# A change to a kernel

A Trainium2 kernel in raw Bass. Each change is traced through the code before it is run; then its result is given, and at the end why.

## The inputs

From the reference program:

~~~python
D_MODEL = 1024
BATCH = 1
SEQ = 256
DEPTH = 2
D_FF = 2816
N_NORMS = 6
EPS = 1e-6
HEAD_DIM = 64
CONV_CH = 512
CONV_K = 31
SWA_HQ = 8
SWA_HKV = 2
SWA_G = SWA_HQ // SWA_HKV
WINDOW = 128
BLK = 128
FOX_H = 16
AB_IN = 2 * CONV_CH + SWA_HQ * HEAD_DIM + 2 * SWA_HKV * HEAD_DIM
AB_OUT = CONV_CH + SWA_HQ * HEAD_DIM
FOX_IN = 3 * FOX_H * HEAD_DIM + FOX_H
FOX_OUT = FOX_H * HEAD_DIM
NEG = -1e30
CHUNK = 64
N_A_LAYERS = DEPTH // 2
N_B_LAYERS = DEPTH - N_A_LAYERS
A_HEADS = 8
A_DQK = D_MODEL // 16
A_DV = D_MODEL // 8
A_QK = A_HEADS * A_DQK
A_V = A_HEADS * A_DV
A_IN = 2 * A_QK + 2 * A_V + 2 * A_HEADS
B_HEADS = 16
B_DH = D_MODEL // B_HEADS
B_DIM = B_HEADS * B_DH
LEFT_CHUNKS = 8
BAND = (LEFT_CHUNKS + 1) * CHUNK
MAX_REL = 256
N_REL = 2 * MAX_REL + 1
D_FF_2 = -(-8 * D_MODEL // (3 * 256)) * 256
NEG_INIT = -1e30
_drawn_inputs = setup_inputs
def setup_inputs(seed=0):
    out = dict(first_inputs(seed))
    for name, value in second_inputs(seed + 1).items():
        if name != "x":
            out[name + "_2"] = value
    return out
def setup_inputs(seed=0):
    import zlib
    import numpy as np
    out = dict(_drawn_inputs(seed))
    spreads = {}
    factors = {'a_g_head_2': 4.106, 'b_rel_bias_2': 8.0, 'kv_norm_g_2': 5.711}
    for name, (base, spread) in spreads.items():
        noise = np.random.default_rng([zlib.crc32(name.encode()), seed]).standard_normal(out[name].shape)
        drawn = base * np.exp(spread * noise) if base else spread * noise
        out[name] = __import__('jax').numpy.asarray(drawn.astype(out[name].dtype))
    for name, factor in factors.items():
        out[name] = (out[name] * factor).astype(out[name].dtype)
    return out
~~~

## The kernel

This version passes the check below. Parts that the changes do not touch are left out, as marked.

~~~python
import itertools
from contextlib import ExitStack
import concourse.bass as bass
from concourse import mybir
F32 = mybir.dt.float32
F32R = mybir.dt.float32r
BF16 = mybir.dt.bfloat16
ALU = mybir.AluOpType
ACT = mybir.ActivationFunctionType
AX_X = mybir.AxisListType.X
P = 128
S = 256
T = S // P
D = 1024
KB = D // P
# ... lines 16 to 19 left out
RING = 3
CH = 512
CB = CH // P
TAPS = 31
# ... lines 24 to 44 left out
O_BLOCK = {SWA: 4, FOX: 0, REL: 0}
# ... lines 46 to 50 left out
PHASES = 4
TURNS = 8
PE_CB = 3
# ... lines 54 to 129 left out
        at = steps.index(s) + 1
# ... lines 131 to 148 left out
def program(nc, A, out):
# ... lines 150 to 154 left out
    with ExitStack() as ctx:
        def sb(name, shape, dt=F32):
            return ctx.enter_context(nc.sbuf_tensor(name, shape, dt))
        def sem(name):
            return ctx.enter_context(nc.semaphore(name))
# ... lines 160 to 166 left out
        xt_hi, xt_lo = xt[:, :, 0:S], xt[:, :, S:2 * S]
# ... lines 168 to 170 left out
        rstd = sb("rstd", [P, T])
# ... lines 172 to 183 left out
        r_row = sb("r_row", [P, S])
        ident = sb("ident", [P, P])
# ... lines 186 to 199 left out
        kt = sb("kt", [P, 8, S])
        dist = kt[:, 0:2, :].rearrange("p a b -> p (a b)")[:, 0:3 * P]
# ... lines 202 to 206 left out
        a_pad = sb("a_pad", [P, TAPS - 1 + S])
        xn_blocks = xn[:, :, :].rearrange("p t n -> p (t n)").rearrange("p (b n) -> p b n", n=S)
        a_late = xn_blocks[:, 0:PE_CB, :]
        acc_odd = xn_blocks[:, 3, :]
        acc = xn_blocks[:, 4:8, :]
        a_phases = mx[:, :, :].rearrange("p a b -> p (a b)")[:, 0:PE_CB * 4 * (TAPS - 1 + S)]\
# ... lines 213 to 218 stand in the diff
        o_gate = mx[:, 0:8, :].rearrange("p a b -> p (a b)").rearrange("p (t n) -> p t n", t=T)
        og_gain = kt[:, 4:8, :].rearrange("p a b -> p (a b)")
        zw = sb("zw", [P, KB, 32])
        by_32 = sb("by_32", [P, 32])
# ... lines 223 to 249 left out
        ps = ctx.enter_context(nc.psum_tensor("ps", [P, 8, 512], F32))
# ... lines 251 to 262 left out
        piece_used = sem("piece_used")
# ... lines 264 to 314 left out
        by_32_made = sem("by_32_made")
        lf_step = sem("lf_step")
        conv_turned = sem("conv_turned")
        a_made = sem("a_made")
        a_turned = sem("a_turned")
# ... lines 320 to 330 stand in the diff
        centered = sem("centered")
        squared = sem("squared")
        var_made = sem("var_made")
        conv_rstd = sem("conv_rstd")
        conv_normed = sem("conv_normed")
# ... lines 336 to 389 left out
        def chunks_before(s):
            return sum(1 for x in steps[:steps.index(s)] if x["kind"] == "proj")
        def out_half(s, n):
            return (n // 2) ^ (s["mixer"] == SWA)
        def evacuated(n):
            chunks = [x["scaled"] for x in steps if x["kind"] == "proj"][:n]
            of = chunks[-1]
            return (proj_scaled if of else proj_read), sum(1 for c in chunks if c == of)
        r_by = lambda n: r_row[:, :].unsqueeze(1).to_broadcast([P, n, S])
# ... lines 399 to 404 stand in the diff
                return 6
            return 4 * (s["slot"] % 2)
        Z_BANK, SUMS_BANK = 2, 7
        def bank_reader(s):
            n = [x["chunk"] for x in steps if x["kind"] == "proj" and x["n"] and x["slot"] == s["slot"] - 1]
# ... lines 410 to 499 left out
        def _(pool):
# ... lines 501 to 515 left out
            const(nc.gpsimd.memset(ident[:, :], 0.0))
            select(ident[:, :], [[-1, P]], 0, 1, 1.0)
# ... lines 518 to 532 left out
            def weigh(m):
                piece = [s["piece"] for s in steps if s["kind"] == "mix" and s["mixer"] == m][0] + 1
                raw_piece, hi_piece, lo_piece = (v[piece % RING] for v in (raw, w_hi, w_lo))
                for u in range(PAIRS[m]):
                    h, pr = 2 * (PAIR0[m] + u), prob[u % 3]
                    pool.wait_ge(rmass_made, RMASS0[m] + u + 1)
                    for q in range(T):
                        cols = slice(P * q, P * q + P * (q + 1))
# ... lines 541 to 544 left out
                    if 2 <= u < 6:
                        part = slice(512 * (u - 2), 512 * (u - 1))
# ... lines 547 to 560 left out
            for cols, base in ((slice(0, P), 0), (slice(P, 3 * P), P)):
# ... lines 562 to 577 left out
            pool.dma_start(conv_rows[0:TAPS, :], A["conv_w"][0]).then_inc(small_landed, 16)
            for n, name in enumerate(("conv_b", "conv_ln_g", "conv_ln_b")):
                pool.dma_start(conv_rows[TAPS + n:TAPS + n + 1, :], A[name]).then_inc(small_landed, 16)
            pool.dma_start(sinks[:, :], spread(A["swa_sinks"][0])).then_inc(small_landed, 16)
            pool.wait_ge(consts_made, N_CONST)
            late = A["conv_w"][0][:, (CB - PE_CB) * P:CH]
            for n in range(PHASES):
                turns = len(range(n, TAPS, PHASES))
                by_group = conv_phases[0:turns, :].rearrange("q (g s c) -> q g s c", s=PHASES, c=32)
                pool.dma_start(by_group[:, :, n, :], late[n:TAPS:PHASES, :].rearrange("q (g c) -> q g c", c=32))\
                    .then_inc(small_landed, 16)
            gate_columns(FOX)
            for u, s in enumerate(gained):
                if u + 2 < len(gained):
# ... lines 592 to 606 left out
                    if s is last_gain[FOX]:
                        weigh(FOX)
                    if s is last_gain[REL]:
                        weigh(REL)
                    if s["kind"] == "pre" and s["to_swa"]:
# ... lines 612 to 623 stand in the diff
            def link(ins):
                nonlocal n_step
                n_step += 1
                ins.then_inc(act_step, 1)
            def linked():
                if n_step:
                    act.wait_ge(act_step, n_step)
            def hi(p, more=0, more_landed=0):
                slot = p % RING
                act.wait_ge(raw_landed[slot], landed(p) + more_landed)
                if p >= RING or not isinstance(more, int):
                    act.wait_ge(piece_used, p - RING + 1 + more)
                nc.scalar.copy(w_hi[slot][:, :], raw[slot][:, :]).then_inc(hi_made, 1)
            hi_upto, hi_skip = next_splits(hi)
            def border_hi(p, part):
                slot, cols = p % RING, slice(part * PIECE // 2, (part + 1) * PIECE // 2)
                act.wait_ge(raw_landed[slot], landed(p))
                act.wait_ge(piece_used, p - RING + 1)
                nc.scalar.copy(w_hi[slot][:, cols], raw[slot][:, cols]).then_inc(hi_made if part else border_hi_half, 1)
            def first_hi(k):
                part = slice(512 * k, 512 * (k + 1))
                act.wait_ge(first_landed[k], 32)
                nc.scalar.copy(w_hi[0][:, part], raw[0][:, part]).then_inc(first_hi_made if k < 3 else hi_made, 1)
            def root(src, ln, dst, eps_tile, made):
# ... lines 648 to 650 left out
                nc.scalar.activation(dst, ln, ACT.Exp, scale=-0.5).then_inc(made, 1)
            def post_square(s, t):
# ... lines 653 to 656 left out
                else:
                    act.wait_ge(piece_used, s["piece"])
# ... lines 659 to 666 left out
            def pre_square(s, t):
# ... lines 668 to 675 left out
                root(ssq[:, t:t + 1], lnv[:, t:t + 1], rstd[:, t:t + 1], epst[:, 0:1], rstd_made)
            def turn(s, *groups):
                for g in groups:
                    t, half, bank = group_place(s, g)
                    if s["kind"] == "again":
                        act.wait_ge(piece_used, s["piece"] - 1 + half)
                    act.wait_ge(turned, 4 * s["turn"] + g + 1)
                    nc.scalar.copy(xt_hi[:, 4 * half:4 * half + 4, t * P:(t + 1) * P],
# ... lines 684 to 715 left out
            def ffn(s):
                f, p = s["index"], s["piece"]
                def hidden_hi(src, dst):
                    nc.scalar.copy(dst[:, :, :], src).then_inc(ht_hi_made, 1)
                def chunk_(c, odd, more=0, more_landed=0, pieces=True, copy=False):
                    if copy:
                        act.wait_ge(piece_used, p + 4 + more)
                        nc.scalar.copy(gu_part, ps[:, GU_LOOP:GU_LOOP + 4, S:2 * S]).then_inc(gu_copied, 1)
# ... lines 724 to 732 left out
                for t, used in enumerate(((gu_tile0, f + 1), (piece_used, p + 2))):
                    act.wait_ge(*used)
                    act.wait_ge(rstd_made, T * s["stat"] + t + 1)
                    nc.scalar.activation(sg[:, t, :], ps[:, GU_BANKS[0][t], 0:FC], ACT.Silu,
                                         scale=rstd[:, t:t + 1]).then_inc(silu_made, 1)
# ... lines 738 to 740 left out
                nc.scalar.copy(r_row[:, :], ps[:, R_BANK, 0:S]).then_inc(r_row_made, 1)
# ... lines 742 to 744 left out
                chunk_(1, 1, copy=True)
                with act.Fori(2, NC - 1, 2) as c:
                    chunk_(c, 0, 3 * (c - 1), 32 * (c - 1), copy=True)
                    chunk_(c + 1, 1, 3 * c, 32 * c, copy=True)
                for k in range(2):
# ... lines 750 to 753 left out
                    nc.scalar.copy(ht_hi[0][:, k, :], hid[:, k, :]).then_inc(ht_hi_made if k else ht_hi_first_half, 1)
# ... lines 755 to 759 left out
            def proj(s):
                m, form, what, b0 = s["mixer"], s["form"], s["what"], half_of(s) if s["n"] else None
# ... lines 762 to 784 left out
                if s.get("spread"):
                    act.wait_ge(r_row_turned, s["r"] + 1)
                    nc.scalar.copy(r_row[:, :], ps[:, b0 + 2, 0:S]).then_inc(r_row_made, 1)
# ... lines 788 to 797 left out
                if s["n"]:
                    act.wait_ge(piece_used, last + 1)
                if s.get("first") and s.get("defer"):
                    act.wait_ge(rstd_made, T * (s["stat"] + 1))
                if form == "token":
                    at = 512 * int(what[1])
                    for t in range(T):
                        if what[0] == "v":
                            done = nc.scalar.mul(vt[:, t, at:at + 512], ps[:, b0 + t, :], rstd[:, t:t + 1])
                        else:
                            done = nc.scalar.activation(o_gate[:, t, at:at + 512], ps[:, b0 + t, :], ACT.Sigmoid,
                                                        scale=rstd[:, t:t + 1])
                elif form == "gates":
                    act.wait_ge(gates_made, GATES[m] + 1)
                    linked()
                    nc.scalar.copy(z_rows, ps[:, Z_BANK, 0:S]).then_inc(z_rows_made, 1)
                    hi_upto(last + RING)
                    act.wait_ge(gates_made, GATES[m] + 2)
                    for t in range(T):
                        done = nc.scalar.mul(z[:, t, :], ps[:, Z_BANK + 1, 16 * t:16 * t + 16], rstd[:, t:t + 1])
                elif form == "sums":
                    act.wait_ge(gates_made, GATES[m] + 3)
                    done = nc.scalar.copy(c_rows[:, :], ps[:, SUMS_BANK, 0:S])
# ... lines 821 to 831 left out
            def proj_swa(s):
                what, b0, last = s["what"], half_of(s), s["piece"] + s["n"] - 1
                if s["form"] == "glu":
                    g = int(what[1])
                    if g == 0:
                        act.wait_ge(conv_turned, 1)
                        nc.scalar.copy(conv_cols[:, :, :],
                                       ps[:, 7, 0:CB * (TAPS + 3)].rearrange("p (b n) -> p b n", b=CB))\
# ... lines 840 to 842 left out
                    else:
                        act.wait_ge(r_row_turned, s["r"] + 1)
                        nc.scalar.copy(r_row[:, :], ps[:, b0 + 2, 0:S]).then_inc(r_row_made, 1)
                        act.wait_ge(a_turned, 1)
                        nc.scalar.copy(a_late[:, 0, :], ps[:, 3, 0:S]).then_inc(a_late_made, 1)
                        hi_upto(last + RING - 1)
                    act.wait_ge(piece_used, last + 1)
                    if g:
                        act.wait_ge(*evacuated(s["chunk"]))
                    for t in range(T):
                        ins = nc.scalar.activation(sg[:, t, :], ps[:, b0 + t, FC:2 * FC], ACT.Sigmoid,
                                                   scale=rstd[:, t:t + 1])
# ... lines 855 to 858 left out
                elif what == "q0":
                    act.wait_ge(a_turned, 2)
                    nc.scalar.copy(a_late[:, 1:3, :], ps[:, 7, :].rearrange("p (b n) -> p b n", b=2))\
                        .then_inc(a_late_made, 1)
                    hi_upto(last + RING - 1)
                    act.wait_ge(piece_used, last + 1)
                    for odd in range(2):
                        r = slice(64 * odd, 64 * odd + 64)
                        for kv in range(2):
                            ins = nc.scalar.mul(qs[64 * kv:64 * kv + 64, odd:4:2, :],
                                                ps[r, b0 + 2 * kv:b0 + 2 * kv + 2, 0:S], DH ** -0.5)
# ... lines 870 to 879 stand in the diff
                pr = decay[u] if m == MLSTM else prob[u % 3]
                act.wait_ge(top_made, n + 1)
                if u >= 3 and m != MLSTM:
                    act.wait_ge(prob_turned, n - 2)
                if m == MLSTM:
# ... lines 885 to 889 left out
                for e in range(2):
                    for q in range(T):
                        cols = slice(P * q, P * q + P * (q + 1))
# ... lines 893 to 897 left out
            def turned_probs(m, u):
                bank = QK_BANK[u] if m == MLSTM else 4
                act.wait_ge(prob_turned, PAIR0[m] + u + 1)
                nc.scalar.copy(prob_t[u % 2][:, :, :], ps[:, bank:bank + 2, 0:3 * P]).then_inc(prob_t_made, 1)
            def values_hi(m, u):
                act.wait_ge(o_made, PAIR0[m] + u + 1)
                nc.scalar.copy(xt_hi[:, O_BLOCK[m] + u, :], ps[:, o_bank(m, u), 0:S]).then_inc(o_hi_made, 1)
# ... lines 905 to 925 left out
            def mix_swa(s):
# ... lines 927 to 938 left out
                twos = [slice(2 * g, 2 * g + 2) for g in range(2)]
# ... lines 940 to 949 left out
                for g, two in enumerate(twos):
                    act.wait_ge(conv_normed, g + 1)
                    for b in (2 * g, 2 * g + 1):
                        link(nc.scalar.activation(a_sq[:, b, :], a_in[:, b, :], ACT.Silu,
                                                  bias=conv_cols[:, b, TAPS + 2:TAPS + 3],
                                                  scale=conv_cols[:, b, TAPS + 1:TAPS + 2]))
                    linked()
                    nc.scalar.copy(xt_hi[:, two, :], a_sq[:, two, :]).then_inc(conv_hi, 1)
                nc.scalar.preload_act_table_set(TABLES)
                hi_upto(p + RING)
            def pair_squares(u):
# ... lines 961 to 974 left out
                if u % 2:
                    act.wait_ge(hs_sq, u + 1)
                    four = slice(2 * u - 2, 2 * u + 2)
# ... lines 978 to 1007 left out
        def _(dve):
# ... lines 1009 to 1021 left out
            lo_upto, lo_skip = next_splits(lo)
# ... lines 1023 to 1041 left out
            def post_half(s, t, half):
                y, xh = ps[:, 2 * t + half, :], half_cols(x, t, half)
                if s["g"] is None:
                    if t == 0:
                        dve.wait_ge(y_tile0, s["y"] + 1)
                    else:
                        dve.wait_ge(piece_used, s["piece"])
# ... lines 1049 to 1082 left out
            def turn(s, *groups):
                for g in groups:
# ... lines 1085 to 1087 left out
                    nc.vector.tensor_tensor(xt_lo[place], ps[:, bank, :].rearrange("p (k n) -> p k n", k=4),
                                            xt_hi[place].bitcast(F32), ALU.subtract).then_inc(xt_lo_made, 1)
            def norms(s):
# ... lines 1091 to 1115 left out
                lo_upto(p + RING - 1)
# ... lines 1117 to 1121 left out
            def diagonals():
                for t in range(T):
                    ins = nc.vector.tensor_scalar(r_diag[:, t, :], ident[:, :], rstd[:, t:t + 1], None, ALU.mult)
                ins.then_inc(r_diag_made, 1)
            def ffn(s):
# ... lines 1127 to 1131 left out
                def chunk_(c, odd, more=0):
                    dve.wait_ge(piece_used, p + 4 + more)
                    summed = 2 * (NC - 2) * f + 2 * (c - 1)
                    dve.wait_ge(gu_copied, (NC - 2) * f + c)
                    for n, dst in enumerate((sg, hid)):
                        if n == 1:
                            dve.wait_ge(ht_lo_made, NC * f + c)
                        two = slice(GU_LOOP + 2 * n, GU_LOOP + 2 * n + 2)
# ... lines 1140 to 1153 left out
                def last_half(k):
                    dve.wait_ge(*((piece_used, p + 3 * NC - 2) if k else (gu_first_half, f + 1)))
                    nc.vector.tensor_tensor(sg[:, k, :], ps[:, GU_LAST[k], 0:S], r_row[:, :], ALU.mult)\
# ... lines 1157 to 1159 left out
                    nc.vector.tensor_tensor(hid[:, k, :], ps[:, GU_LAST[k], S:2 * S], r_row[:, :], ALU.mult)\
# ... lines 1161 to 1168 left out
                for t in range(T):
                    dve.wait_ge(silu_made, (NC + 1) * f + t + 1)
                    nc.vector.scalar_tensor_tensor(out=hid[:, t, :], in0=ps[:, GU_BANKS[0][t], FC:2 * FC],
                                                   scalar=rstd[:, t:t + 1], in1=sg[:, t, :],
# ... lines 1173 to 1190 left out
            def taps(first, last):
                for j in range(first, last):
# ... lines 1193 to 1197 left out
                    elif j == 0:
                        ins = nc.vector.tensor_scalar(dst, shifted, tap, conv_cols[:, 0, TAPS:TAPS + 1],
# ... lines 1200 to 1203 left out
                if last == TAPS:
                    dve.wait_ge(conv_made, TAPS)
                    nc.vector.tensor_tensor(acc[:, 0, :], acc[:, 0, :], acc_odd, ALU.add).then_inc(conv_made, 1)
            def proj_swa(s):
                what, b0, last = s["what"], half_of(s), s["piece"] + s["n"] - 1
                if s["form"] == "glu":
# ... lines 1210 to 1213 left out
                    else:
                        dve.wait_ge(a_turned, 1)
                        nc.vector.tensor_copy(a_pad[:, TAPS - 1:], ps[:, 2, 0:S]).then_inc(a_made, 1)
# ... lines 1217 to 1219 left out
                    for t in range(T):
                        ins = nc.vector.scalar_tensor_tensor(out=hid[:, t, :], in0=ps[:, b0 + t, 0:FC],
                                                             scalar=rstd[:, t:t + 1], in1=sg[:, t, :],
                                                             op0=ALU.mult, op1=ALU.mult)
                    ins.then_inc(proj_scaled, 1)
                    lo_upto(last + RING - 1)
                    if g:
                        taps(5, 12)
                    if g == 0:
# ... lines 1229 to 1232 left out
                        for b in range(PE_CB):
                            ins = nc.vector.tensor_tensor(
                                conv_stand[b], ps[:, 7, S + n * b:S + n * (b + 1)].unsqueeze(2).to_broadcast([P, n, 32]),
                                by_32[:, :].unsqueeze(1).to_broadcast([P, n, 32]), ALU.mult)
                        ins.then_inc(conv_stands, 1)
# ... lines 1238 to 1250 stand in the diff
                m, form, what = s["mixer"], s["form"], s["what"]
                last = s["piece"] + s["n"] - 1
                after = steps[steps.index(s) + 1]
                if after["kind"] == "again":
                    lo_upto(last + RING - 2)
                    turn(after, 0, 1)
                    lo_upto(last + RING - 1)
                    turn(after, 2, 3)
                if what == EARLY.get(m):
                    lo_upto(last)
# ... lines 1261 to 1263 left out
                    lo_upto(last + 1)
# ... lines 1265 to 1273 left out
                    dve.wait_ge(piece_used, last + 1)
# ... lines 1275 to 1277 left out
                if decays:
                    lo_upto(last + 1)
                    for u in decays:
                        if u == 3:
                            lo_upto(last + RING - 1)
                        tops(m, u)
                if m == MLSTM and what == "v1":
                    lo_upto(last)
                    normalise(m, 0)
                    normalise(m, 1)
                    lo_upto(last + 1)
                    hs(0)
                    lo_upto(last + RING - 1)
# ... lines 1291 to 1295 left out
                if s["scaled"]:
                    lo_upto(last + (1 if decays else RING - 1))
                    blocks, at = ps[:, half_of(s):half_of(s) + 4, 0:S], 4 * int(what[1])
                    dve.wait_ge(piece_used, last + 1)
                    dve.wait_ge(r_row_made, s["r"] + 1)
                    if what[0] == "k":
                        ins = nc.vector.tensor_tensor(kt[:, at:at + 4, :], blocks, r_by(4), ALU.mult)
                    else:
                        ins = nc.vector.scalar_tensor_tensor(out=qs[:, at:at + 4, :], in0=blocks, scalar=DH ** -0.5,
                                                             in1=r_by(4), op0=ALU.mult, op1=ALU.mult)
                    ins.then_inc(proj_scaled, 1)
                if what == "q0":
                    lo_upto(last + RING - 1)
                else:
                    lo_upto(last + RING - (after["kind"] != "proj"))
                if form == "gates":
                    base = LF_STEPS * (m == MLSTM)
                    dve.wait_ge(*evacuated(s["chunk"] + 1))
# ... lines 1314 to 1347 left out
                if form == "sums":
                    dve.wait_ge(*evacuated(s["chunk"] + 1))
# ... lines 1350 to 1370 left out
                if what in ("o0", "o1"):
                    dve.wait_ge(*evacuated(s["chunk"] + 1))
# ... lines 1373 to 1422 left out
            def values_lo(m, u):
                dve.wait_ge(o_hi_made, O_PAIR0[m] + u + 1)
                kb = O_BLOCK[m] + u
# ... lines 1426 to 1588 left out
        def _(pe):
            def three(o, xh, xl, wh, wl, start, stop, stands="x"):
                for n, (a, b) in enumerate(((xh, wh), (xl, wh), (xh, wl))):
                    if stands == "w":
                        a, b = b, a
                    ins = nc.tensor.matmul(o, a, b, start=start and n == 0, stop=stop and n == 2)
                return ins
            def threes(group, stands="x", between=None):
                for n, (hi_lo_a, hi_lo_b) in enumerate(((0, 0), (1, 0), (0, 1))):
                    for o, xh, xl, wh, wl, start, stop in group:
                        a, b = (xh, xl)[hi_lo_a], (wh, wl)[hi_lo_b]
                        if stands == "w":
                            a, b = b, a
                        ins = nc.tensor.matmul(o, a, b, start=start and n == 0, stop=stop and n == 2)
                        if n == 1 and between:
                            between()
                            between = None
                return ins
            def split(p, more=0):
                pe.wait_ge(lo_made, p + 1 + more)
            def x_blocks(kb, t):
                place = (slice(None), kb, slice(t * P, (t + 1) * P))
                return xt_hi[place], xt_lo[place]
# ... lines 1612 to 1623 left out
            def half_product(o, p, half, t, ends=(0, KB - 1), part=range(4)):
                w = [v[p % RING] for v in (w_hi, w_lo)]
                for k in part:
                    kb = 4 * half + k
# ... lines 1628 to 1642 left out
            def turn_glu(g, places):
                pe.wait_ge(*evacuated(g + 1))
# ... lines 1645 to 1649 left out
            def first_product(s, banks, tile0):
                p, pre = s["piece"], steps[steps.index(s) - 1]
                turn_at = 4 * s["after_turn"]
                def blocks(t, half, part, low=False, start=False, stop=False):
# ... lines 1654 to 1659 left out
                for t in range(T):
# ... lines 1661 to 1668 left out
                    if t == 1:
                        ins.then_inc(piece_used, 1)
# ... lines 1671 to 1684 left out
                ins.then_inc(piece_used, 1)
# ... lines 1686 to 1691 left out
            def opening_product(s, banks):
                pre = steps[steps.index(s) - 1]
                def blocks(t, half, part, low=False, start=False, stop=False):
# ... lines 1695 to 1715 left out
                blocks(1, 0, 1).then_inc(piece_used, 1)
# ... lines 1717 to 1724 left out
                blocks(0, 1, 0, low=True, stop=True).then_inc(gu_tile0, 1)
                blocks(1, 1, 0, low=True, stop=True).then_inc(piece_used, 1)
# ... lines 1727 to 1732 left out
            def ffn(s):
                f, p = s["index"], s["piece"]
                def last_gate_up(q):
                    for half in range(2):
                        slot = (q + half) % RING
                        split(q + half)
                        for bs in ((0, 1, 2, 3),) if half == 0 else ((0, 2), (1, 3)):
                            for k in range(4):
                                kb = 4 * half + k
                                col = [slice(512 * k + b * P, 512 * k + (b + 1) * P) for b in range(4)]
                                ins = threes([(ps[:, GU_LAST[b % 2], (b // 2) * S:(b // 2 + 1) * S],
                                               xt_hi[:, kb, :], xt_lo[:, kb, :], w_hi[slot][:, col[b]],
                                               w_lo[slot][:, col[b]], (kb, b // 2) == (0, 0),
                                               (kb, b // 2) == (KB - 1, 1)) for b in bs], stands="w")
                            if bs == (0, 2):
                                ins.then_inc(gu_first_half, 1)
                        ins.then_inc(piece_used, 1)
                def gate_up(q, more=0, first=False):
                    groups = ((1, 3), (0, 2)) if first else ((0, 1, 2, 3),)
                    for half in range(2):
                        slot = (q + half) % RING
                        col = lambda k, b: slice(512 * k + b * P, 512 * k + (b + 1) * P)
# ... lines 1755 to 1762 left out
                        for k, b in itertools.product(range(4), range(4)):
                            ins = nc.tensor.matmul(ps[:, GU_LOOP + b, 0:S], w_lo[slot][:, col(k, b)],
                                                   xt_hi[:, 4 * half + k, :], start=False, stop=half == 1 and k == 3)
                        ins.then_inc(piece_used, 1)
                        if first and half == 0:
                            rows_between()
                def down_block(q, k, t, odd, start=False, stop=False, between=None):
                    h = (slice(None), k, slice(t * P, (t + 1) * P))
                    col = [slice(k * D + n * 512, k * D + (n + 1) * 512) for n in range(2)]
                    return threes([(ps[:, 2 * t + n, :], ht_hi[odd][h], ht_lo[odd][h], w_hi[q % RING][:, col[n]],
                                    w_lo[q % RING][:, col[n]], start and k == 0, stop and k == 1)
                                   for n in range(2)], between=between)
                def down(chunk, q, odd, more=0, start=False):
# ... lines 1776 to 1780 left out
                    ins.then_inc(piece_used, 1)
# ... lines 1782 to 1785 left out
                def rows_between():
                    pe.wait_ge(hid_made, (NC + 1) * f + T)
                    for k in range(2):
                        for t in range(T):
                            ins = nc.tensor.transpose(ps[:, HT_BANK, k * S + t * P:k * S + (t + 1) * P],
                                                      hid[:, t, k * P:(k + 1) * P], ident[:, :])
# ... lines 1792 to 1816 left out
                down_block(q, 1, 1, 1).then_inc(piece_used, 1)
                down_block(q + 1, 0, 1, 0)
                pre = steps[steps.index(s) + 2]
                down_block(q + 1, 1, 1, 0, stop=True,
                           between=(lambda: turn(pre, 0)) if pre["kind"] == "pre" else None).then_inc(piece_used, 1)
# ... lines 1822 to 1828 left out
            def proj(s):
                m, form, what, b0, p = s["mixer"], s["form"], s["what"], half_of(s) if s["n"] else None, s["piece"]
                if s["n"] and bank_reader(s):
                    pe.wait_ge(*evacuated(bank_reader(s)))
                if what in ("v0", "a0"):
                    first_product(s, (b0, b0 + 1), False)
# ... lines 1835 to 1838 left out
                if what == "q0" and m == SWA:
                    pe.wait_ge(a_made, 1)
                    pe.wait_ge(a_late_made, 1)
                    pe.wait_ge(conv_stands, 1)
                elif what == "kv":
                    pe.wait_ge(a_late_made, 2)
                    pe.wait_ge(r_row_made, s["r"] + 1)
                if form == "gates":
                    pe.wait_ge(consts_made, N_CONST)
                    pe.wait_ge(zw_landed, 32 * (1 + (m == MLSTM)))
                    for n, (first, xs) in enumerate(itertools.product((0, 4), (xt_hi, xt_lo))):
# ... lines 1850 to 1853 left out
                elif form == "sums":
                    pe.wait_ge(lf_made, 1 + (m == MLSTM))
                    last = m != MLSTM
                    for t in range(T):
# ... lines 1858 to 1861 left out
                        if m == MLSTM:
                            ins = nc.tensor.matmul(o, ig[:, t, :], ident[:, :], start=False, stop=True)
                    ins.then_inc(gates_made, 1)
                elif form == "both":
                    split(p)
                    slot = p % RING
# ... lines 1868 to 1878 stand in the diff
                else:
                    if m == MLSTM and what in ("q0", "v1"):
                        pe.wait_ge(prob_made, PAIR0[m] + (1 if what == "q0" else 3))
                    for half in range(2):
                        slot = (p + half) % RING
# ... lines 1884 to 1887 left out
                        for two, k in ((two, k) for two in ((0, 2) if by_two else (0,)) for k in range(4)):
                            if two and k == 0:
                                pe.wait_ge(xt_lo_made, 4 * (s["after_turn"] + 1))
                            kb = 4 * half + k
                            ends = (kb == 0, kb == KB - 1)
                            cols = slice(512 * k, 512 * (k + 1))
                            wh, wl = w_hi[slot][:, cols], w_lo[slot][:, cols]
                            if form in ("token", "glu"):
                                ins = threes([(ps[:, b0 + t, :], *x_blocks(kb, t), wh, wl, *ends)
                                              for t in range(T)])
                                if kb == 1 and steps[steps.index(s) - 1]["form"] == "gates":
                                    z_by_token(m)
                            else:
                                ins = threes([(ps[:, b0 + b, 0:S], xt_hi[:, kb, :], xt_lo[:, kb, :],
                                               wh[:, b * P:(b + 1) * P], wl[:, b * P:(b + 1) * P], *ends)
                                              for b in range(two, two + 2 if by_two else 4)], stands="w")
# ... lines 1904 to 1907 left out
                        ins.then_inc(piece_used, 1)
                        if half == 0 and s.get("spread"):
                            rows_of_root(s, b0 + 2)
                        if half == 0 and what == "a1":
                            turn_glu(0, (ps[:, 2, 0:S], ps[:, 3, 0:S]))
                        if half == 0 and after["kind"] == "again":
                            pe.wait_ge(*evacuated(s["chunk"]))
# ... lines 1915 to 1917 left out
            def last_queries(s):
                m, p, b0 = s["mixer"], s["piece"], half_of(s)
                def blocks(half, k, bs):
                    slot, kb = (p + half) % RING, 4 * half + k
                    col = [slice(512 * k + b * P, 512 * k + (b + 1) * P) for b in range(4)]
                    return threes([(ps[:, b0 + b // 2, (b % 2) * S:(b % 2 + 1) * S], xt_hi[:, kb, :], xt_lo[:, kb, :],
                                    w_hi[slot][:, col[b]], w_lo[slot][:, col[b]], (kb, b % 2) == (0, 0),
                                    (kb, b % 2) == (KB - 1, 1)) for b in bs], stands="w")
                split(p)
                for k in range(4):
                    ins = blocks(0, k, (0, 2, 1, 3))
                    if k == 3:
                        ins.then_inc(piece_used, 1)
                    if k == 0:
                        pe.wait_ge(*evacuated(s["chunk"]))
# ... lines 1933 to 1936 left out
                for k in range(4):
                    ins = blocks(1, k, (0, 1))
# ... lines 1939 to 1943 left out
                for k in range(4):
                    ins = blocks(1, k, (2, 3))
# ... lines 1946 to 1950 left out
                ins.then_inc(piece_used, 1)
            def pairs_inside(s, half, k):
                at = (s["what"], half, k)
                if at in (("k0", 0, 3), ("q0", 0, 3), ("v1", 0, 1)):
                    pe.wait_ge(*evacuated(s["chunk"]))
# ... lines 1956 to 1966 left out
                    turn_probs(s, 0)
                elif at == ("v1", 0, 3):
                    values(MLSTM, 0)
                    turn_probs(s, 1)
# ... lines 1971 to 1979 stand in the diff
                    for c in range(4):
                        at = PHASES * q
                        ins = nc.tensor.matmul(ps[32 * c:32 * c + 32, CONV_BANKS[b], 0:S],
                                               conv_stand[b][:, TURNS * c + q, :], a_phases[:, b, c, at:at + S],
                                               start=q == 0, stop=q == TURNS - 1)
# ... lines 1985 to 1993 stand in the diff
                conv_block(1)
                turn_probs(s, 1)
                scores(SWA, 3)
                conv_block(2)
                pe.wait_ge(conv_made, TAPS + 1 + 2)
                values(SWA, 0)
                turn_probs(s, 2)
                pe.wait_ge(conv_made, TAPS + 1 + 3)
# ... lines 2002 to 2015 left out
                ins.then_inc(piece_used, 1)
                pe.wait_ge(conv_rstd, 1)
                out_piece(o, 1)
            rows = [slice(64 * e, 64 * e + 64) for e in range(2)]
# ... lines 2020 to 2026 left out
            def qk(u):
                if u == 2:
                    pe.wait_ge(prob_t_made, PAIR0[MLSTM] + 2)
                products(qs[:, u, :], kt[:, u, :], QK_BANK[u], True, True).then_inc(qk_made, 1)
            def scores(m, u):
                n, kb = PAIR0[m] + u, 0 if m == SWA else u
# ... lines 2033 to 2053 left out
                ins = products(qs[:, u, :], kt[:, kb, :], bank0, m == REL, m != FOX)
                if m == FOX:
                    ins = products(aug_h[u % 2], aug_k, bank0, False, True)
                ins.then_inc(scores_made, 1)
            def turn_probs(s, u):
# ... lines 2059 to 2065 stand in the diff
                pr = decay[u] if m == MLSTM else prob[u % 3]
                bank = QK_BANK[u] if m == MLSTM else 4
                for e in range(2):
                    for g in range(3):
                        ins = nc.tensor.transpose(ps[:, bank + e, g * P:(g + 1) * P],
                                                  pr[:, e, g * P:(g + 1) * P], ident[:, :])
                ins.then_inc(prob_turned, 1)
            def values(m, u):
# ... lines 2074 to 2087 left out
                else:
                    if u >= 2:
                        pe.wait_ge(o_lo_made, O_PAIR0[m] + u - 1)
                    for c, qt, key in SEGMENTS:
                        for e in range(2):
                            c0 = (e if m == SWA else 2 * u + e) * DH
                            v = v_swa if m == SWA else vt
# ... lines 2095 to 2097 left out
            def mix(s):
                m = s["mixer"]
                U = PAIRS[m]
                for k in range(2, U):
# ... lines 2102 to 2108 left out
                    if k == 2:
                        pe.wait_ge(*evacuated(chunks_before(s)))
# ... lines 2111 to 2115 left out
            def mix_mlstm(s):
                q, half = s["out"]["piece"], out_half(s["out"], 0)
                ends = (4 * half, None)
                qk(2)
                turn(s, 0, 1)
                pe.wait_ge(*evacuated(chunks_before(s)))
# ... lines 2122 to 2125 left out
                half_product(ps[:, 0, :], q, half, 0, ends)
# ... lines 2127 to 2129 left out
                half_product(ps[:, 1, :], q + 1, half, 0, ends)
                pe.wait_ge(xt_lo_made, 4 * s["turn"] + 2)
                values(MLSTM, 3)
                half_product(ps[:, 2, :], q, half, 1, ends).then_inc(piece_used, 1)
                half_product(ps[:, 3, :], q + 1, half, 1, ends, range(3))
                turn(s, 2, 3)
                half_product(ps[:, 3, :], q + 1, half, 1, ends, range(3, 4)).then_inc(piece_used, 1)
            def late_low(o, p, half, t, x_first):
# ... lines 2138 to 2140 left out
                for n, (part, w) in enumerate(passes):
# ... lines 2142 to 2145 left out
                    for k in range(4):
                        ins = nc.tensor.matmul(o, x_blocks(4 * half + k, t)[part], w[:, 512 * k:512 * (k + 1)],
# ... lines 2148 to 2156 left out
            def out_piece(s, n, tiles=range(T)):
# ... lines 2158 to 2161 left out
                if t == T - 1:
                    ins.then_inc(piece_used, 1)
            def out_(s):
# ... lines 2165 to 2173 left out
                for t, n in ((0, 0), (0, 1), (1, 0), (1, 1)):
                    o, ends, early = ps[:, 2 * t + n, :], (None, 4 * half + 3), ()
# ... lines 2176 to 2189 left out
                    if t == 1:
                        ins.then_inc(piece_used, 1)
# ... lines 2192 to 2232 left out
~~~

## The check

Each version is built for the chip and then run in the instruction-level simulator with its race detector on. The run must end, and the outputs must be finite and agree with the reference within bounds. A version can fail by a data race, a semaphore race, a deadlock, NaN or inf, wrong values, a read of memory that it has not written, or a refusal by the build. The simulator fills memory that was never written with NaN and refuses most reads of bytes that still belong to an earlier tile. The race detector takes semaphore waits and drains, with what follows from them, as order. Queue order serves between TensorE's matmuls and transposes, except in the row-tile case below; on another engine it does not order a compute instruction's write after an earlier compute instruction's read, whatever the distance. It also counts as data races, when nothing orders them, two engines on one PSUM bank and 32-partition quadrant, reads included; two matmuls from different row tiles of one tiling mode into one bank and quadrant; and two Pool instructions in which different Q7 cores both read or both write the same 16 partitions, the cores being counted from each operand's start partition. A wait on an engine's compute instruction covers its earlier compute instructions. Most reads of SBUF or PSUM bytes last written under another tensor's name are refused, padding included.

## Change 1, to the kernel above

~~~diff
--- before.py
+++ after.py
@@ -213,6 +213,7 @@
             .rearrange("p (b c n) -> p b c n", b=PE_CB, c=4)
         conv_stand = [v.rearrange("p (g n) -> p g n", n=32) for v in (vt[:, 0, :], vt[:, 1, :], junk[:, :])]
         conv_phases = qs[0:TURNS, 0:2 * PE_CB, :].rearrange("p a b -> p (a b)")
+        v_swa_t = kt[:, 1, :]
         v_swa = qs[:, 4, :].rearrange("p (t n) -> p t n", t=T)
         conv_rows = kt[0:TAPS + 3, 4:6, :].rearrange("p a b -> p (a b)")
         conv_cols = sb("conv_cols", [P, CB, TAPS + 3])
@@ -320,11 +321,13 @@
         a_late_made = sem("a_late_made")
         glu_gated = sem("glu_gated")
         q_copied = sem("q_copied")
+        k_swa_made = sem("k_swa_made")
+        v_swa_turned = sem("v_swa_turned")
         v_swa_made = sem("v_swa_made")
         conv_ready = sem("conv_ready")
         conv_stands = sem("conv_stands")
         phases_padded = sem("phases_padded")
-        conv_spread = sem("conv_spread")
+        conv_spread = [sem(f"conv_spread{n}") for n in range(2)]
         conv_summed = sem("conv_summed")
         conv_made = sem("conv_made")
         mean_made = sem("mean_made")
@@ -399,6 +402,7 @@
         def o_bank(m, u):
             return 7 - u % 2 if m == SWA else 6 + u % 2
         MEAN_BANK, VAR_BANK = 1, 3
+        V_SWA_BANK = 5
         CONV_BANKS = (6, 7, 6)
         def half_of(s):
             if s["mixer"] == MLSTM and s["what"] == "v1" or s["what"] == EARLY.get(s["mixer"]):
@@ -612,12 +616,13 @@
                         for pad in (slice(0, TAPS - 1), slice(S + TAPS - PHASES, S + TAPS - 1)):
                             nc.gpsimd.memset(a_phases[:, :, :, pad], 0.0).then_inc(phases_padded, 1)
                         pool.wait_ge(phases_padded, 2)
-                        pool.wait_ge(a_late_made, 2)
-                        for c in range(4):
-                            for n in range(PHASES):
-                                at = TAPS - 1 - n
-                                pool.dma_start(a_phases[32 * n:32 * n + 32, :, c, at:at + S],
-                                               a_late[32 * c:32 * c + 32, :, :]).then_inc(conv_spread, 16)
+                        for made, blocks in ((1, slice(0, 1)), (2, slice(1, PE_CB))):
+                            pool.wait_ge(a_late_made, made)
+                            for c in range(4):
+                                for n in range(PHASES):
+                                    at = TAPS - 1 - n
+                                    pool.dma_start(a_phases[32 * n:32 * n + 32, blocks, c, at:at + S],
+                                                   a_late[32 * c:32 * c + 32, blocks, :])                                        .then_inc(conv_spread[made - 1], 16)
         @block.scalar
         def _(act):
             n_step = 0
@@ -870,10 +875,9 @@
                     ins.then_inc(q_copied, 1)
                     hi_upto(last + RING)
                 else:
-                    act.wait_ge(piece_used, last + 1)
-                    for t in range(T):
-                        ins = nc.scalar.mul(v_swa[:, t, :], ps[:, b0 + 2 + t, 0:P], rstd[:, t:t + 1])
-                    ins.then_inc(v_swa_made, 1)
+                    act.wait_ge(v_swa_turned, 1)
+                    nc.scalar.copy(v_swa[:, :, :], ps[:, V_SWA_BANK, 0:S].rearrange("p (t n) -> p t n", t=T))\
+                        .then_inc(v_swa_made, 1)
             def probs(m, u):
                 n, h = PAIR0[m] + u, 2 * (PAIR0[m] + u)
                 bank0 = DECAY_BANK[u] if m == MLSTM else 2 * (u % 2)
@@ -1238,13 +1242,14 @@
                     lo_upto(last + RING)
                 elif what == "q0":
                     taps(12, TAPS)
-                    lo_upto(last + RING - 1)
                     dve.wait_ge(q_copied, 1)
                     dve.wait_ge(r_row_made, s["r"] + 1)
                     nc.vector.tensor_tensor(qs[:, 0:4, :], qs[:, 0:4, :], r_by(4), ALU.mult).then_inc(proj_scaled, 1)
                 else:
                     dve.wait_ge(piece_used, last + 1)
                     nc.vector.tensor_tensor(kt[:, 0, :], ps[:, b0, 0:S], r_row[:, :], ALU.mult)\
+                        .then_inc(k_swa_made, 1)
+                    nc.vector.tensor_tensor(v_swa_t, ps[:, b0 + 1, 0:S], r_row[:, :], ALU.mult)\
                         .then_inc(proj_scaled, 1)
                     lo_upto(last + RING - 1)
             def proj(s):
@@ -1868,11 +1873,9 @@
                     wh, wl = (w[slot][:, :].rearrange("p (k n) -> p k n", k=KB) for w in (w_hi, w_lo))
                     for kb in range(KB):
                         ends = (kb == 0, kb == KB - 1)
-                        three(ps[:, b0, 0:S], xt_hi[:, kb, :], xt_lo[:, kb, :], wh[:, kb, 0:P], wl[:, kb, 0:P],
-                              *ends, stands="w")
-                        for t in range(T):
-                            ins = three(ps[:, b0 + 2 + t, 0:P], *x_blocks(kb, t), wh[:, kb, P:2 * P],
-                                        wl[:, kb, P:2 * P], *ends)
+                        ins = threes([(ps[:, b0 + b, 0:S], xt_hi[:, kb, :], xt_lo[:, kb, :],
+                                       wh[:, kb, b * P:(b + 1) * P], wl[:, kb, b * P:(b + 1) * P], *ends)
+                                      for b in range(2)], stands="w")
                     ins.then_inc(piece_used, 1)
                 elif what == EARLY.get(m):
                     last_queries(s)
@@ -1971,9 +1974,8 @@
                 elif at == ("v1", 1, 0):
                     values(MLSTM, 1)
             def conv_block(b):
-                if b == 0:
-                    pe.wait_ge(conv_spread, 16 * 4 * PHASES)
-                    pe.wait_ge(v_swa_made, 1)
+                if b < 2:
+                    pe.wait_ge(conv_spread[b], 16 * 4 * PHASES)
                 if b == 2:
                     pe.wait_ge(conv_made, TAPS + 1 + 1)
                 for q in range(TURNS):
@@ -1985,9 +1987,14 @@
                 ins.then_inc(conv_summed, 1)
             def mix_swa(s):
                 o, q, half = s["out"], s["out"]["piece"], out_half(s["out"], 0)
-                pe.wait_ge(*evacuated(chunks_before(s)))
+                pe.wait_ge(k_swa_made, 1)
                 scores(SWA, 0)
                 scores(SWA, 1)
+                pe.wait_ge(*evacuated(chunks_before(s)))
+                for t in range(T):
+                    ins = nc.tensor.transpose(ps[:, V_SWA_BANK, t * P:(t + 1) * P], v_swa_t[:, t * P:(t + 1) * P],
+                                              ident[:, :])
+                ins.then_inc(v_swa_turned, 1)
                 conv_block(0)
                 turn_probs(s, 0)
                 scores(SWA, 2)
@@ -2059,7 +2066,7 @@
                 m = s["mixer"]
                 n = PAIR0[m] + u
                 if m == SWA and u == 0:
-                    pe.wait_ge(*evacuated(chunks_before(s)))
+                    pe.wait_ge(v_swa_made, 1)
                 if m != MLSTM and u:
                     pe.wait_ge(prob_t_made, n)
                 pe.wait_ge(prob_normed, n + 1)
~~~

### Trace

1. Hunks in order.
   - `v_swa_t = kt[:, 1, :]` is a new view.
   - New semaphores `k_swa_made` and `v_swa_turned`; `conv_spread` becomes a list of two.
   - `V_SWA_BANK = 5`.
   - Pool spreads `a_late` in two rounds of 16 DMAs, block 0 and then blocks 1 to 2.
   - ACT in kv now copies bank 5 into `v_swa` after `v_swa_turned`.
   - DVE in q0 loses one `lo_upto`; in kv it writes `kt[:, 0, :]` (`k_swa_made`) and `v_swa_t` (`proj_scaled`).
   - PE in kv makes K and V both channel-major, in b0 and b0+1.
   - `conv_block` waits per part. `mix_swa` starts on `k_swa_made` and transposes V into bank 5.
   - `turn_probs` for SWA u=0 waits on `v_swa_made`.

2. Spread counts. Each round has c in 0..3 and n in 0..3, so 16 DMAs of 16, giving 256. The wait is `16 * 4 * PHASES` = 256 on each semaphore, which is the full count. `conv_block(0)` reads `a_phases[:, 0]` after `conv_spread[0]`, `conv_block(1)` reads block 1 after `conv_spread[1]`, and `conv_block(2)` follows on the same PE queue. With n=0, `at`=30 and the columns are 30..285; with n=3, 27..282; the row has 286. Shapes are [32,1,256] and [32,2,256] on both sides. The pad memsets touch some of these columns, but `pool.wait_ge(phases_padded, 2)` stands before both rounds.

3. Is each source block written before its DMA? `a_late_made` reaches 1 on `a_late[:, 0, :]` and 2 on `a_late[:, 1:3, :]`, which matches the slices. ACT's second write is disjoint from the block the first round reads.

4. kv banks. q0 reads banks b0..b0+3 and a1 has r_row in b0+2 with glu outputs in b0 and b0+1. With slots alternating, a1 and kv share b0=4, while q0 has 0. So kv now uses banks 4 and 5, and 6 and 7 are free of it. Bank 5 was read by the glu of a1; `bank_reader` waits for an evacuation before kv, and the wait for `r_row_made` and `a_late_made` 2 covers ACT's reads of 6 and 7. `threes(..., stands="w")` gives out = w.T @ x: 128 channels by 256 tokens. Columns P:2P of the weight are the V half, as before. Each bank holds one group, started at kb=0 and stopped at kb=7.

5. Does PE kv still get its low split, now that the q0 `lo_upto` is gone? Let a1 end at piece L; q0 is L+1 and L+2, kv is L+3. DVE leaves the glu branch with `lo_upto(last + RING)`, argument L+3. The body of `next_splits` is left out. The printed uses fit an inclusive bound: before `wait_ge(piece_used, last + 1)` stands `hi_upto(last + RING - 1)`, whose piece last+2 needs piece_used = last, and after the wait `last + RING` needs last+1, by `piece_used, p - RING + 1`. Read so, piece L+3 is split in a1. An exclusive bound would leave it unsplit, and DVE kv would wait for `piece_used` while PE waits for `lo_made`: a hang. The inclusive reading is the natural one, but this stays the open risk.

6. The remaining splits: DVE kv then runs `lo_upto(last + RING - 1)`, to L+5. The high parts come from ACT's q0 `hi_upto(last + RING)`, also L+5, issued before ACT blocks in kv. No split is lost; L+4 only comes later, and its first use is the out product inside the mix.

7. Could ACT blocking on `v_swa_turned` close a cycle? PE reaches that increment through `k_swa_made`, `scores` 0 and 1, and `evacuated(...)`. The first and last are DVE increments in kv, needing `piece_used` of kv, `q_copied` and `r_row_made`, all earlier on ACT. Scores 0 and 1 go to banks 0,1 and 2,3 and come before any `probs`. ACT then makes `v_swa_made`, needed first by `turn_probs` 0, and goes on to `probs`. No cycle appears in printed lines.

8. `scores` starting on `k_swa_made`: it reads `qs[:, 0:4]` and `kt[:, 0]`. The DVE scaling of `qs` precedes the counted instruction, and a wait on an engine's compute instruction covers its earlier compute instructions. Banks 0 to 3 were read by ACT for q0; DVE waited for `q_copied` before that, so the reads are ordered too. DVE may still read bank 5 for V at that time, a different bank from 0..3.

9. Transposes into bank 5: DVE's read of bank 5 carries `proj_scaled`, and `evacuated(chunks_before(s))` counts it. kv still increments `proj_scaled` exactly once, so the counts of later chunks stay. `v_swa_t` is written by that very instruction. Input columns t*P..t*P+127 hold tokens of tile t on channel partitions; the transpose puts token on partition and channel in columns, the layout `v_swa[:, t, :]` wants. fp32 in, fp32 out, 256 columns of a 512-column bank. The per-token factor comes from `r_row` before the turn instead of `rstd` after it; the same factor.

10. Who next writes bank 5? `turn_probs` for SWA writes `bank + e` with bank 4, so 4 and 5. Does it run over ACT's copy? Its u=0 call now has `pe.wait_ge(v_swa_made, 1)`, the increment of that copy. Between them stands only `conv_block(0)`, in bank 6. The same wait orders `values(SWA, 0)` behind the data.

11. `conv_block(0)` dropped `v_swa_made`, which protected banks 6 and 7 from ACT's old reads. Those reads are gone; the older ones are covered in step 4.

12. `qs[:, 4, :]` overlaps `conv_phases` on partitions 0..7. The PE reads of those happen in the glu steps, long before `v_swa_turned` on the PE queue. `kt[:, 1, :]` overlaps `dist` columns 256..383. `dist` readers are left out; the passing kernel already overwrites its first 256 columns at this place, which does not prove the rest idle. Yet `dist` belongs to the constants section, and PE passed `consts_made` or later waits for most of it. FOX later rewrites kt behind its own `piece_used`, after the turn on PE. `conv_rows` is blocks 4:6, disjoint.

13. Operands: DVE takes one PSUM input and one SBUF input, ACT reads PSUM and writes SBUF, and Pool touches no PSUM. All legal.

14. Weighing. No certain fault is found. The riskiest new access is ACT's read of bank 5 against the prob transposes, closed by `pe.wait_ge(v_swa_made, 1)`. Remaining doubt lies in the unseen bound of `lo_upto` (a hang) and unseen `dist` readers (a race). The forecast is that the version passes.

Verdict before the run: it passes the check (chance of passing: 84 in 100).

### Result

The version passed the check.

## Why change 1 passed

A near version failed with a semaphore race:

~~~text
SemaphoreRace: PE (I-5494) waits for semaphore $177 conv_spread >= 256, which can be met by Pool (I-737) (incremented it to 16), Pool (I-738) (incremented it to 32), Pool (I-739) (incremented it to 48), Pool (I-740) (incremented it to 64), Pool (I-741) (incremented it to 80), Pool (I-742) (incremented it to 96), Pool (I-743) (incremented it to 112), Pool (I-744) (incremented it to 128), Pool (I-745) (incremented it to 144), Pool (I-746) (incremented it to 160), Pool (I-747) (incremented it to 176), Pool (I-748) (incremented it to 192), Pool (I-749) (incremented it to 208), Pool (I-750) (incremented it to 224), Pool (I-751) (incremented it to 240), Pool (I-752) (incremented it to 256) and als [cut]
~~~

From that version to this one:

~~~diff
--- before.py
+++ after.py
@@ -328,5 +328,5 @@
         conv_stands = sem("conv_stands")
         phases_padded = sem("phases_padded")
-        conv_spread = sem("conv_spread")
+        conv_spread = [sem(f"conv_spread{n}") for n in range(2)]
         conv_summed = sem("conv_summed")
         conv_made = sem("conv_made")
@@ -623,5 +623,5 @@
                                     at = TAPS - 1 - n
                                     pool.dma_start(a_phases[32 * n:32 * n + 32, blocks, c, at:at + S],
-                                                   a_late[32 * c:32 * c + 32, blocks, :]).then_inc(conv_spread, 16)
+                                                   a_late[32 * c:32 * c + 32, blocks, :])                                        .then_inc(conv_spread[made - 1], 16)
         @block.scalar
         def _(act):
@@ -1976,5 +1976,5 @@
             def conv_block(b):
                 if b < 2:
-                    pe.wait_ge(conv_spread, 16 * 4 * PHASES * (b + 1))
+                    pe.wait_ge(conv_spread[b], 16 * 4 * PHASES)
                 if b == 2:
                     pe.wait_ge(conv_made, TAPS + 1 + 1)
~~~

The place most easily broken is the split spread. Pool issues 16 DMAs for block 0, waits only for `a_late_made` to reach 2, and issues 16 more without waiting for the first round to land.

In the near version both rounds incremented one `conv_spread`, and `conv_block(0)` waited for 256. The message says this wait of PE (I-5494) can be met by Pool (I-737) to (I-752), exactly 16 increments of 16, "and als [cut]". The rest is cut off; likely it names DMAs of the second round.

The deciding rule is stated by the Trainium skill's page "DMA: Bandwidth & Descriptors": DMAs in flight that share a semaphore can fill its count before an earlier one has landed, and completion is not in issue order. On a chip, block 0 could then be read partly stale (not run).

Here `.then_inc(conv_spread[made - 1], 16)` gives each round its own semaphore, and `pe.wait_ge(conv_spread[b], 16 * 4 * PHASES)` asks for 256, the whole of that round. Block 2 rides on `conv_spread[1]`, waited for in `conv_block(1)`, earlier on the PE queue. The kernel before the change was protected by one total wait for all of its 16 DMAs.

The trace in hindsight. The forecast was right. Step 2 decided it: 4 × 4 DMAs of 16 make 256 on each semaphore, the full count. It did not say that one semaphore for both rounds would race, so the danger that the near run shows was closed without being named, and step 14 ranked bank 5 higher. One clause of step 7 is false: `piece_used` of kv is incremented by PE, not by ACT; only `q_copied` and `r_row_made` come from ACT. Its conclusion stands, since PE finishes the kv product before `mix_swa` on its own queue. Step 5 rested on an assumed inclusive bound of `lo_upto`, step 4 on unprinted slot numbers, and step 12 on unseen readers of `dist`. The pass settles, for the simulator, that no hang came from the removed `lo_upto` and that no race over `dist` was reported.

To carry over. When a batch of DMAs behind one total wait is split into rounds that can be in flight together, check that each partial wait has a semaphore of its own and asks for the full count of its round.
